# A change to a kernel

A Trainium2 kernel in Tile for eight cores. Each change is traced through the code before it is run; then its result is given, and at the end why.

## The inputs

From the reference program:

~~~python
D_MODEL = 1024
BATCH = 1
SEQ = 256
DEPTH = 2
N_SELF = DEPTH // 2
N_CROSS = DEPTH - N_SELF
N_DENSE = (DEPTH + 1) // 2
N_MOE = DEPTH // 2
CONV_WIDTH = 3
N_HEADS = 16
HEAD_DIM = D_MODEL // N_HEADS
BLOCK_Q = 128
D_FF = 2816
D_FF_EXPERT = 2816
N_EXPERTS = 8
TOP_K = 2
RMS_EPS = 1e-6
kernel_name = "yoco_shortconv_stickbreaking_moe"
_drawn_inputs = setup_float32
def setup_float32(seed: int = 0) -> dict:
    key = jax.random.key(0)
    ks = jax.random.split(key, 16)
    f32 = jnp.float32
    d = D_MODEL
    def nrm(k, shape, fan_in):
        return jax.random.normal(k, shape, f32) * (fan_in ** -0.5)
    def gain(k, shape):
        return 1.0 + 0.02 * jax.random.normal(k, shape, f32)
    return {
        "x": jax.random.normal(ks[0], (BATCH, SEQ, d), f32),
        "g_mix": gain(ks[1], (DEPTH, d)),
        "g_ffn": gain(ks[2], (DEPTH, d)),
        "g_final": gain(ks[3], (d,)),
        "a_w_in": nrm(ks[4], (N_SELF, d, 3 * d), d),
        "a_conv_w": nrm(ks[5], (N_SELF, CONV_WIDTH, d), CONV_WIDTH),
        "a_w_out": nrm(ks[6], (N_SELF, d, d), d),
        "g_kv": gain(ks[7], (d,)),
        "w_kv": nrm(ks[8], (d, 2 * d), d),
        "b_w_q": nrm(ks[9], (N_CROSS, d, d), d),
        "b_w_o": nrm(ks[10], (N_CROSS, d, d), d),
        "ffn_w_gu": nrm(ks[11], (N_DENSE, d, 2 * D_FF), d),
        "ffn_w_down": nrm(ks[12], (N_DENSE, D_FF, d), D_FF),
        "moe_w_router": nrm(ks[13], (N_MOE, d, N_EXPERTS), d),
        "moe_w_gu": nrm(ks[14], (N_MOE, N_EXPERTS, d, 2 * D_FF_EXPERT), d),
        "moe_w_down": nrm(ks[15], (N_MOE, N_EXPERTS, D_FF_EXPERT, d), D_FF_EXPERT),
    }
def setup_float32(seed=0):
    import zlib
    import numpy as np
    out = dict(_drawn_inputs(seed))
    spreads = {}
    factors = {}
    for name, (base, spread) in spreads.items():
        noise = np.random.default_rng([zlib.crc32(name.encode()), seed]).standard_normal(out[name].shape)
        drawn = base * np.exp(spread * noise) if base else spread * noise
        out[name] = __import__('jax').numpy.asarray(drawn.astype(out[name].dtype))
    for name, factor in factors.items():
        out[name] = (out[name] * factor).astype(out[name].dtype)
    return out
def setup_inputs():
    return {k: jnp.asarray(v).astype(jnp.bfloat16) for k, v in setup_float32(0).items()}
~~~

## The kernel

This version passes the check below. Lines that stand in the diff are not repeated here, as marked.

~~~python
import numpy as np
import concourse.bass as bass
from concourse import mybir
F32 = mybir.dt.float32
BF = mybir.dt.bfloat16
U32 = mybir.dt.uint32
AF = mybir.ActivationFunctionType
ALU = mybir.AluOpType
AX = mybir.AxisListType
# ... lines 10 to 17 stand in the diff
        "a_w_out": (None, None, CORES),
        "a_conv_w": (None, None, CORES),
        "b_w_q": (None, None, CORES),
        "b_w_o": (None, None, CORES),
        "ffn_w_down": (None, CORES, None),
        "moe_w_router": (None, CORES, None),
        "moe_w_gu": (None, CORES, None, None),
        "moe_w_down": (None, CORES, None, None),
        "g_ffn": (None, CORES),
    }
# ... lines 28 to 33 stand in the diff
        for e in range(9):
            selp[r * 9 + e, e] = 1.0
        selp[r * 9 + 8, 9:] = 1.0
    seld = nc.inline_tensor(selp, "selp")
    eid = nc.inline_tensor(
        np.repeat(np.arange(8, dtype=np.float32)[:, None], 128, 1)[:, :, None].copy(), "eid"
    )
    with (
        tc.sbuf_pool(name="w", bufs=1) as wp,
        tc.sbuf_pool(name="a", bufs=1) as ap,
        tc.sbuf_pool(name="rot", bufs=2) as rp,
# ... lines 45 to 51 stand in the diff
            return pq.tile([128, 512], F32, name=name, tag="aux", bufs=2)
        stream = []
        def wload(dst, src):
            d = nc.sync.dma_start(out=dst, in_=src)
            if len(stream) >= DEPTH:
                tc.add_manual_dep(d.ins, stream[-DEPTH].ins.name, sync_dep, reason="pace")
            stream.append(d)
# ... lines 59 to 84 stand in the diff
        for kk in range(2):
            wload(wout[:, kk * 4 : kk * 4 + 4, :], osrc[:, kk * 4 : kk * 4 + 4, :])
        wfg = wp.tile([128, 8, 2, 352], BF, name="wfg")
        fsrc = ins["ffn_w_gu"][0].rearrange("(k p) (t c) -> p k t c", p=128, t=2)
        for t in range(2):
            for kk in range(4):
                ks = slice(kk * 2, kk * 2 + 2)
                wload(wfg[:, ks, t, :], fsrc[:, ks, t, bass.ds(pid * 352, 352)])
        wfd = wp.tile([128, 3, 1024], BF, name="wfd")
        for kk in range(3):
            n = 96 if kk == 2 else 128
            wload(wfd[0:n, kk, :], ins["ffn_w_down"][0][kk * 128 : kk * 128 + n])
        wkv = wp.tile([128, 8, 2, 128], BF, name="wkv")
        ksrc = ins["w_kv"].rearrange("(k p) (t c) -> p k t c", p=128, t=2)
        wq = wp.tile([128, 8, 128], BF, name="wq")
        qsrc = ins["b_w_q"][0].rearrange("(k p) c -> p k c", p=128)
        wo = wp.tile([128, 8, 128], BF, name="wo")
        wosrc = ins["b_w_o"][0].rearrange("(k p) c -> p k c", p=128)
        for t in range(2):
            for kk in range(2):
                ks = slice(kk * 4, kk * 4 + 4)
                wload(wkv[:, ks, t, :], ksrc[:, ks, t, bass.ds(pid * 128, 128)])
        for w, s in ((wq, qsrc), (wo, wosrc)):
            for kk in range(2):
                ks = slice(kk * 4, kk * 4 + 4)
                wload(w[:, ks, :], s[:, ks, :])
        wr = ap.tile([128, 8], BF, name="wr")
        nc.scalar.dma_start(out=wr[:], in_=ins["moe_w_router"][0])
        gfb = ap.tile([128, 1024], BF, name="gfb")
        wload(gfb[:], ins["g_final"].rearrange("(o d) -> o d", o=1).broadcast_to([128, 1024]))
        gf1 = ap.tile([128, 128], BF, name="gf1")
        wload(gf1[:], ins["g_ffn"][1:2, :].broadcast_to([128, 128]))
        ecol = ap.tile([128, 1], F32, name="ecol")
        nc.sync.dma_start(out=ecol[:], in_=eid[bass.ds(pid, 1)].rearrange("o p f -> (o p) f"))
        sel = ap.tile([72, 137], F32, name="sel")
        nc.scalar.dma_start(out=sel[:], in_=seld[:, :])
        sel_l = sel[:, 0:9]
        sel_b = sel[:, 9:137]
        mgu = wp.tile([128, 8, 5632], BF, name="mgu")
        msrc = ins["moe_w_gu"][0, 0].rearrange("(k p) c -> p k c", p=128)
        for c in range(11):
            for t in range(2):
                c0 = t * 2816 + c * 256
                for kk in range(2):
# ... lines 129 to 142 stand in the diff
            nc.gpsimd.affine_select(
                out=t[:], in_=t[:], compare_op=op, fill=fill, base=base, pattern=[[step, 128]], channel_multiplier=cm
            )
            return t
        identb = tri("identb", BF, 0.0, 1.0, 0, 1, -1, ALU.is_equal)
# ... lines 148 to 155 stand in the diff
        nc.vector.memset(eps[:], 1e-6)
# ... lines 157 to 192 stand in the diff
            for k in range(8):
                nc.tensor.matmul(p[:, 0:256], win[:, k, t, :], hT[:, k, :], start=(k == 0), stop=(k == 7))
            pin.append(p)
            if t == 0:
                psb = aux("psb")
# ... lines 198 to 221 stand in the diff
            if stat is not None:
                st = rp.tile([72, 256], F32, name="strecv", tag="strecv")[0 : 8 * rows, :]
                bufs.append(st)
            with tc.collective(replica_groups=G, shared_outs=bufs, sems=len(bufs)) as cc:
                kw = dict(rearrange="R p S f -> S p R f") if a2a else dict(repeat="R p f -> S p R f")
# ... lines 227 to 232 stand in the diff
        def stat_row(name, xT):
            sq = ap.tile([128, 256], BF, name="sq", tag="sq")
            nc.scalar.activation(sq[:], xT, AF.Square)
            p = aux("pst")
            nc.tensor.matmul(p[0:1, 0:256], onesb[:, 0:1], sq[:], start=True, stop=True)
            st = ap.tile([9, 256], F32, name=name, tag="st", bufs=2)[0:1, :]
            nc.scalar.copy(st, p[0:1, 0:256])
            return st
        def bcast_rstd(name, lhsT, st):
            p = aux("pbc")
            nc.tensor.matmul(p[:, 0:256], lhsT, st, start=True, stop=True)
            rb = ap.tile([128, 256], F32, name=name, tag="rb", bufs=2)
            rstd_of(rb[:], p[:, 0:256])
            return rb
# ... lines 247 to 268 stand in the diff
            w = c1 - c0
            pg = psum("pg")
            for k in range(8):
                nc.tensor.matmul(pg[:w, 0:256], wfg[:, k, 0, c0:c1], h1[:, k, :], start=(k == 0), stop=(k == 7))
# ... lines 273 to 278 stand in the diff
            nc.vector.tensor_mul(g1[:w, :], pg[:w, 0:256], rb1[:w, :])
            nc.scalar.activation(sg[:w, :], g1[:w, :], AF.Silu)
            nc.vector.tensor_mul(u1[:w, :], pu[:w, 0:256], rb1[:w, :])
            nc.vector.tensor_mul(aT[:w, m, :], sg[:w, :], u1[:w, :])
        dpart = ap.tile([128, 8, 256], BF, name="dpart", tag="b4")
        for m2 in range(4):
            p = psum("pd")
            for i in range(2):
                m = m2 * 2 + i
                for k in range(3):
                    w = 96 if k == 2 else 128
                    nc.tensor.matmul(
                        p[:, i * 256 : (i + 1) * 256],
                        wfd[:w, k, m * 128 : (m + 1) * 128],
                        aT[:w, k, :],
                        start=(k == 0),
                        stop=(k == 2),
                    )
            dst = dpart[:, 2 * m2 : 2 * m2 + 2, :].rearrange("p a b -> p (a b)")
            if m2 % 2 == 0:
# ... lines 299 to 320 stand in the diff
            nc.tensor.transpose(ptt[:, j * 128 : (j + 1) * 128], x2T[:, j * 128 : (j + 1) * 128], identf[:])
        nc.vector.tensor_copy(x2t[:], ptt[:, 0:256])
        pk = psum("pk")
        for k in range(8):
            nc.tensor.matmul(pk[:, 0:256], wkv[:, k, 0, :], h2[:, k, :], start=(k == 0), stop=(k == 7))
        pqr = psum("pqr")
        for k in range(8):
            nc.tensor.matmul(pqr[:, 0:256], wq[:, k, :], h2[:, k, :], start=(k == 0), stop=(k == 7))
        rb2 = bcast_rstd("rb2", onesf[0:8, :], s2)
        ptk = aux("ptk")
        for j in range(2):
            nc.tensor.matmul(
                ptk[:, j : j + 1], s2[:, j * 128 : (j + 1) * 128], onesf[0:8, 0:1], start=True, stop=True
            )
        rt2 = ap.tile([128, 2], F32, name="rt2")
        rstd_of(rt2[:], ptk[:, 0:2])
        kT = ap.tile([128, 256], BF, name="kT")
        qT = ap.tile([128, 256], BF, name="qT")
        vv = ap.tile([128, 2, 128], BF, name="vv")
        nc.vector.tensor_mul(kT[:], pk[:, 0:256], rb2[:])
        nc.vector.scalar_tensor_tensor(qT[:], pqr[:, 0:256], 0.125, rb2[:], ALU.mult, ALU.mult)
        za, zb = [], []
        for h in range(2):
            sl = slice(h * 64, h * 64 + 64)
            z0 = psum("z0")
            z1 = psum("z1")
            nc.tensor.matmul(z0[:, 0:256], kT[sl, 0:128], qT[sl, :], start=True, stop=False)
            nc.tensor.matmul(z0[:, 0:128], identb[:], mask[:], start=False, stop=True)
            nc.tensor.matmul(z1[:, 0:128], kT[sl, 128:256], qT[sl, 128:256], start=True, stop=False)
            nc.tensor.matmul(z1[:, 0:128], identb[:], mask[:], start=False, stop=True)
            za.append(z0)
            zb.append(z1)
        pv = psum("pv")
        for j in range(2):
            for k in range(8):
                nc.tensor.matmul(
                    pv[:, j * 128 : (j + 1) * 128],
                    h2[:, k, j * 128 : (j + 1) * 128],
                    wkv[:, k, 1, :],
                    start=(k == 0),
                    stop=(k == 7),
                )
        sps = []
        for h in range(2):
            ab = ap.tile([128, 384], F32, name="ab", tag="ab", bufs=2)
            nc.scalar.activation(ab[:, 0:256], za[h][:, 0:256], AF.Abs)
            nc.scalar.activation(ab[:, 256:384], zb[h][:, 0:128], AF.Abs)
            nc.scalar.activation(ab[:], ab[:], AF.Exp, scale=-1.0)
            nc.scalar.activation(ab[:], ab[:], AF.Ln, bias=1.0)
            sp = ap.tile([128, 384], BF, name="sp", tag="sp", bufs=2)
            nc.vector.scalar_tensor_tensor(sp[:, 0:256], za[h][:, 0:256], 0.0, ab[:, 0:256], ALU.max, ALU.add)
            nc.vector.scalar_tensor_tensor(sp[:, 256:384], zb[h][:, 0:128], 0.0, ab[:, 256:384], ALU.max, ALU.add)
            sps.append(sp)
# ... lines 374 to 380 stand in the diff
            nc.tensor.matmul(
                za[h][:, 0:256], ntri[:], sp[:, 0:256], start=False, stop=True, skip_group_check=True
            )
            nc.tensor.matmul(
                za[h][:, 128:256], nones[:], sp[:, 256:384], start=False, stop=True, skip_group_check=True
            )
            nc.tensor.matmul(
                zb[h][:, 0:128], ntri[:], sp[:, 256:384], start=False, stop=True, skip_group_check=True
            )
            at = ap.tile([128, 384], BF, name="at", tag="at", bufs=2)
            nc.scalar.activation(at[:, 0:256], za[h][:, 0:256], AF.Exp)
            nc.scalar.activation(at[:, 256:384], zb[h][:, 0:128], AF.Exp)
            nc.tensor.matmul(po[sl, 0:256], vv[:, 0, sl], at[:, 0:256], start=True, stop=False)
            nc.tensor.matmul(po[sl, 128:256], vv[:, 1, sl], at[:, 256:384], start=False, stop=True)
        nc.vector.tensor_copy(omine[:], po[:, 0:256])
        oall, _ = exchange(omine[:])
        wl = ap.tile([128, 9], F32, name="wl")
        nc.vector.memset(wl[:], 0.0)
        nc.vector.tensor_copy(wl[:, 0:8], wr[:])
        on9 = ap.tile([128, 9], BF, name="on9")
        nc.vector.memset(on9[:], 0.0)
        nc.vector.memset(on9[:, 8:9], 1.0)
        p = psum("pwo")
        for k in range(8):
            nc.tensor.matmul(p[:, 0:256], wo[:, k, :], oall[:, k, :], start=(k == 0), stop=(k == 7))
        pt = psum("pwt")
        for j in range(2):
            for k in range(8):
                nc.tensor.matmul(
                    pt[:, j * 128 : (j + 1) * 128],
                    oall[:, k, j * 128 : (j + 1) * 128],
                    wo[:, k, :],
                    start=(k == 0),
                    stop=(k == 7),
                )
        x3T = ap.tile([128, 256], F32, name="x3T", tag="sg", bufs=2)
        nc.vector.tensor_add(x3T[:], p[:, 0:256], x2T[:])
# ... lines 418 to 427 stand in the diff
            gf1[:].unsqueeze(1).broadcast_to([128, 2, 128]),
            ALU.mult,
        )
        pl = aux("pl")
        nc.tensor.matmul(pl[0:9, 0:256], wl[:], x3f[:], start=True, stop=False)
        nc.tensor.matmul(pl[0:9, 0:256], on9[:], sq3[:], start=False, stop=True)
        st3 = ap.tile([9, 256], F32, name="st3", tag="st", bufs=2)
        nc.scalar.copy(st3[:], pl[0:9, 0:256])
        h3, s3 = exchange(x3g[:].rearrange("p j d -> p (j d)"), st3[:], 9)
        lg = ap.tile([128, 2, 9], F32, name="lg")
        pr = aux("pr")
        for j in range(2):
            nc.tensor.matmul(
                pr[:, j * 16 : j * 16 + 9], s3[:, j * 128 : (j + 1) * 128], sel_l, start=True, stop=True
            )
        nc.vector.tensor_copy(lg[:], pr[:, 0:32].rearrange("p (j e) -> p j e", j=2)[:, :, 0:9])
        rt3 = ap.tile([128, 2], F32, name="rt3")
        rstd_of(rt3[:], lg[:, :, 8])
        m8 = ap.tile([128, 2, 8], F32, name="m8")
        i8 = ap.tile([128, 2, 8], U32, name="i8")
        f8 = ap.tile([128, 2, 2], F32, name="f8")
        for j in range(2):
            nc.vector.max(m8[:, j, :], lg[:, j, 0:8])
            nc.vector.max_index(i8[:, j, :], m8[:, j, :], lg[:, j, 0:8])
        nc.vector.tensor_copy(f8[:], i8[:, :, 0:2])
        eq = ap.tile([128, 2, 2], F32, name="eq")
        nc.vector.tensor_scalar(eq[:], f8[:], ecol[:], None, ALU.is_equal)
        sel2 = ap.tile([128, 2], F32, name="sel2")
        nc.vector.tensor_add(sel2[:], eq[:, :, 0], eq[:, :, 1])
# ... lines 457 to 470 stand in the diff
            )
        dd = ap.tile([128, 2], F32, name="dd")
        nc.vector.tensor_sub(dd[:], m8[:, :, 1], m8[:, :, 0])
# ... lines 474 to 480 stand in the diff
        w2 = ap.tile([128, 2], F32, name="w2")
        nc.vector.tensor_mul(w2[:], ex[:], w1[:])
        gate = ap.tile([128, 2], F32, name="gate")
# ... lines 484 to 512 stand in the diff
            for i in range(2):
# ... lines 514 to 554 stand in the diff
        yr, _ = exchange(yp[:].rearrange("p s j d -> p s (j d)"), a2a=True)
        p = psum("px4")
        for k in range(8):
            nc.tensor.matmul(p[:, 0:256], identb[:], yr[:, k, :], start=(k == 0), stop=(k == 7))
        x4 = ap.tile([128, 256], F32, name="x4", tag="u1", bufs=2)
        nc.vector.tensor_add(x4[:], p[:, 0:256], x3t[:])
        pay = ap.tile([128, 130], F32, name="pay")
        nc.vector.tensor_copy(pay[:, 0:128].bitcast(BF), x4[:])
        for j in range(2):
            sqj = ap.tile([128, 128], F32, name="sqj", tag="sqj", bufs=2)
            nc.scalar.activation(
                sqj[:], x4[:, j * 128 : (j + 1) * 128], AF.Square, accum_out=pay[:, 128 + j : 129 + j]
            )
        fin, _ = exchange(pay[:], shape=(8, 130), dt=F32)
        sf = ap.tile([128, 2], F32, name="sf")
# ... lines 570 to 576 stand in the diff
                ot,
                fin[:, :, j * 64 : (j + 1) * 64].bitcast(BF),
                rf[:, j : j + 1],
                gfb[:].rearrange("p (r d) -> p r d", r=8),
                ALU.mult,
                ALU.mult,
            )
            nc.sync.dma_start(out=out[0, j * 128 : (j + 1) * 128, :], in_=ot.rearrange("p r d -> p (r d)"))
~~~

## The check

Each version is built for the chip and then run in the instruction-level simulator with its race detector on. The run must end, and the outputs must be finite and agree with the reference within bounds. A version can fail by a data race, a semaphore race, a deadlock, NaN or inf, wrong values, a read of memory that it has not written, or a refusal by the build. The simulator fills memory that was never written with NaN and refuses most reads of bytes that still belong to an earlier tile. Tile gives a tile its slot at its first write; tiles of one tag take their slots in the order in which the code first writes them, while other ready work may be reordered; a deadlock over slots is found when the kernel is built. The race detector takes semaphore waits and drains, with what follows from them, as order. Queue order serves between TensorE's matmuls and transposes, except in the row-tile case below; on another engine it does not order a compute instruction's write after an earlier compute instruction's read, whatever the distance. It also counts as data races, when nothing orders them, two engines on one PSUM bank and 32-partition quadrant, reads included; two matmuls from different row tiles of one tiling mode into one bank and quadrant; and two Pool instructions in which different Q7 cores both read or both write the same 16 partitions, the cores being counted from each operand's start partition. A wait on an engine's compute instruction covers its earlier compute instructions. Most reads of SBUF or PSUM bytes last written under another tensor's name are refused, padding included.

## Change 1, to the kernel above

~~~diff
--- before.py
+++ after.py
@@ -10,8 +10,7 @@
 CORES = ("core_a", "core_b", "hbm")
 G = [list(range(8))]
 NEG = -1.0e30
-CAP = 96
-DEPTH = 5
+DEPTH = 3
 LNEXP = "natural_log_exp_and_others"
 def input_shard_spec():
     return {
@@ -28,6 +27,7 @@
 def kernel(tc, ins, outs):
     nc = tc.nc
     out = outs[0]
+    nosync = mybir.DependencyInfo(mybir.DependencyClass.NoSync, mybir.DependencyReason.DATA)
     sync_dep = mybir.DependencyInfo(mybir.DependencyClass.Sync, mybir.DependencyReason.DATA)
     selp = np.zeros((72, 137), np.float32)
     for r in range(8):
@@ -45,7 +45,10 @@
         tc.psum_pool(name="ps", bufs=5) as pp,
         tc.psum_pool(name="ps2", bufs=1) as pq,
     ):
+        def table(name):
+            tc.keep_in_program_order(nc.scalar.preload_act_table_set(name))
         pid = nc.sync.partition_id()
+        pid_a = nc.scalar.partition_id()
         def psum(name):
             return pp.tile([128, 512], F32, name=name, tag="mm")
         def aux(name):
@@ -59,26 +62,35 @@
             return d
         x = ins["x"][0]
         xt = ap.tile([128, 2, 1024], BF, name="xt", tag="xt")
-        for j in range(2):
-            nc.sync.dma_start(out=xt[:, j, :], in_=x[j * 128 : (j + 1) * 128, :])
-        gst = ap.tile([32, 128], BF, name="gst")
-        nc.vector.memset(gst[:], 0.0)
-        nc.scalar.dma_start(out=gst[0:8, :], in_=ins["g_mix"][0].rearrange("(k p) -> k p", p=128))
-        nc.scalar.dma_start(out=gst[8:16, :], in_=ins["g_kv"].rearrange("(k p) -> k p", p=128))
-        nc.scalar.dma_start(out=gst[16:24, :], in_=ins["g_mix"][1].rearrange("(k p) -> k p", p=128))
-        nc.scalar.dma_start(out=gst[24:27, :], in_=ins["a_conv_w"][0])
-        nc.scalar.dma_start(out=gst[27:29, :], in_=ins["g_ffn"][:, :])
-        nc.scalar.preload_act_table_set(LNEXP)
+        nc.sync.dma_start(out=xt[:, 0, :], in_=x[0:128, :])
+        nc.scalar.dma_start(out=xt[:, 1, :], in_=x[128:256, :])
+        gst = ap.tile([24, 128], BF, name="gst")
+        nc.scalar.dma_start(out=gst[0:16, :], in_=ins["g_mix"].rearrange("l (k p) -> (l k) p", p=128))
+        nc.scalar.dma_start(out=gst[16:24, :], in_=ins["g_kv"].rearrange("(k p) -> k p", p=128))
+        table(LNEXP)
+        onesb = ap.tile([128, 128], BF, name="onesb")
+        nc.vector.memset(onesb[:], 1.0)
+        ones512 = onesb[:].unsqueeze(1).broadcast_to([128, 4, 128])
+        def warm(n):
+            d = pq.tile([128, 512], F32, name="warm", tag="warm")
+            for _ in range(n):
+                tc.keep_in_program_order(
+                    nc.tensor.matmul(d[:].rearrange("p (a b) -> p a b", a=4), onesb[:], ones512, start=True, stop=True)
+                )
+        warm(9)
         win = wp.tile([128, 8, 3, 128], BF, name="win")
         wsrc = ins["a_w_in"][0].rearrange("(k p) (t c) -> p k t c", p=128, t=3)
         for t in range(3):
             for kk in range(2):
                 ks = slice(kk * 4, kk * 4 + 4)
                 wload(win[:, ks, t, :], wsrc[:, ks, t, bass.ds(pid * 128, 128)])
+        gst2 = ap.tile([5, 128], BF, name="gst2")
+        nc.scalar.dma_start(out=gst2[0:3, :], in_=ins["a_conv_w"][0])
+        nc.scalar.dma_start(out=gst2[3:5, :], in_=ins["g_ffn"][:, :])
         xs = ap.tile([128, 2, 128], BF, name="xs")
-        nc.sync.dma_start(
+        nc.scalar.dma_start(
             out=xs[:],
-            in_=x.rearrange("(j p) d -> p j d", p=128)[:, :, bass.ds(pid * 128, 128)],
+            in_=x.rearrange("(j p) d -> p j d", p=128)[:, :, bass.ds(pid_a * 128, 128)],
         )
         wout = wp.tile([128, 8, 128], BF, name="wout")
         osrc = ins["a_w_out"][0].rearrange("(k p) c -> p k c", p=128)
@@ -129,14 +141,29 @@
                     ks = slice(kk * 4, kk * 4 + 4)
                     wload(mgu[:, ks, c0 : c0 + 256], msrc[:, ks, c0 : c0 + 256])
         dsrc = ins["moe_w_down"][0, 0].rearrange("(k p) c -> p k c", p=128)
-        mdn = [None] * 22
-        k0 = 0
-        for tag, n in (("md0", 4), ("md1", 4), ("md2", 3), ("wout", 1), ("win", 3), ("wfd", 3), ("wkv", 2), ("wq", 1), ("wo", 1)):
-            t = wp.tile([128, n, 1024], BF, name="mdn_" + tag, tag=tag)
-            for i in range(n):
-                wload(t[:, i, :], dsrc[:, k0 + i, :])
-                mdn[k0 + i] = t[:, i, :]
-            k0 += n
+        mdn = {}
+        for g, parts in enumerate(
+            ((("md0", 22),), (("md1", 22),), (("win", 12), ("wout", 4), ("wfd", 6)), (("wfd", 6), ("wkv", 8), ("wq", 4), ("wo", 4)))
+        ):
+            k0 = 0
+            for tag, n in parts:
+                if (g, tag) == (3, "wfd"):
+                    off = 6
+                else:
+                    off = 0
+                    t = wp.tile([128, 12 if tag == "wfd" else n, 256], BF, name="mdn_" + tag, tag=tag)
+                    if tag == "wfd":
+                        tfd = t
+                if tag == "wfd":
+                    t = tfd
+                i = 0
+                while i < n:
+                    m = min(n - i, 6 if n % 4 else 4)
+                    wload(t[:, off + i : off + i + m, :], dsrc[:, k0 + i : k0 + i + m, g * 256 : (g + 1) * 256])
+                    i += m
+                for i in range(n):
+                    mdn[g, k0 + i] = t[:, off + i, :]
+                k0 += n
         def tri(name, dt, fill, keep, base, cm, step, op):
             t = ap.tile([128, 128], dt, name=name)
             nc.gpsimd.memset(t[:], keep)
@@ -148,8 +175,6 @@
         identf = tri("identf", F32, 0.0, 1.0, 0, 1, -1, ALU.is_equal)
         onesf = ap.tile([128, 128], F32, name="onesf")
         nc.vector.memset(onesf[:], 1.0)
-        onesb = ap.tile([128, 128], BF, name="onesb")
-        nc.vector.memset(onesb[:], 1.0)
         nones = ap.tile([128, 128], BF, name="nones")
         nc.vector.memset(nones[:], -1.0)
         eps = ap.tile([128, 1], F32, name="eps")
@@ -157,36 +182,41 @@
         ntri = tri("ntri", BF, 0.0, -1.0, 0, 1, -1, ALU.is_ge)
         mask = tri("mask", BF, 0.0, NEG, 0, 1, -1, ALU.is_ge)
         utri = tri("utri", BF, 0.0, 1.0, 0, -1, 1, ALU.is_gt)
-        iot = ap.tile([128, CAP], F32, name="iot")
-        nc.gpsimd.iota(iot[:], pattern=[[1, CAP]], base=0, channel_multiplier=0, allow_small_or_imprecise_dtypes=True)
+        iot = ap.tile([128, 256], BF, name="iot")
+        nc.gpsimd.iota(iot[:], pattern=[[1, 256]], base=0, channel_multiplier=0, allow_small_or_imprecise_dtypes=True)
         def rstd_of(dst, ssq):
             n = dst.shape[0]
             nc.scalar.activation(dst, ssq, AF.Ln, scale=1.0 / 1024, bias=eps[:n, :])
             nc.scalar.activation(dst, dst, AF.Exp, scale=-0.5)
-        gps = pq.tile([128, 1024], BF, name="gps", tag="aux", bufs=2)
-        nc.tensor.transpose(gps[:, 0:32], gst[:], identb[0:32, 0:32])
-        gv = ap.tile([128, 32], F32, name="gv")
-        nc.vector.tensor_copy(gv[:], gps[:, 0:32])
         ssq0 = ap.tile([128, 2], F32, name="ssq0")
         junk = ap.tile([128, 1024], BF, name="junk", tag="ys")
         hT = ap.tile([128, 8, 256], BF, name="hT", tag="b4")
+        tps = []
         for j in range(2):
             tp = pp.tile([128, 8, 128], BF, name="tp", tag="mm")
             for k in range(8):
                 nc.tensor.transpose(tp[:, k, :], xt[:, j, k * 128 : (k + 1) * 128], identb[:])
-            js = slice(j * 128, (j + 1) * 128)
-            nc.vector.tensor_tensor(
-                hT[:, 0:5, js], tp[:, 0:5, :], gv[:, 0:5].unsqueeze(2).broadcast_to([128, 5, 128]), ALU.mult
-            )
-            for k in range(5, 8):
-                nc.scalar.mul(hT[:, k, js], tp[:, k, :], gv[:, k : k + 1])
+            tps.append(tp)
+        gps = pq.tile([128, 1024], BF, name="gps", tag="aux", bufs=2)
+        nc.tensor.transpose(gps[:, 0:24], gst[:], identb[0:24, 0:24])
+        gv = ap.tile([128, 24], F32, name="gv")
+        nc.vector.tensor_copy(gv[:], gps[:, 0:24])
+        for kh in range(2):
+            ks = slice(kh * 4, kh * 4 + 4)
+            for j in range(2):
+                nc.vector.tensor_tensor(
+                    hT[:, ks, j * 128 : (j + 1) * 128],
+                    tps[j][:, ks, :],
+                    gv[:, ks].unsqueeze(2).broadcast_to([128, 4, 128]),
+                    ALU.mult,
+                )
         for j in range(2):
             nc.scalar.activation(junk[:], xt[:, j, :], AF.Square, accum_out=ssq0[:, j : j + 1])
         rs0 = ap.tile([128, 2], F32, name="rs0")
         rstd_of(rs0[:], ssq0[:])
         dg = ap.tile([128, 2, 128], F32, name="dg", tag="dg")
         for j in range(2):
-            nc.gpsimd.tensor_scalar_mul(dg[:, j, :], identf[:], rs0[:, j : j + 1])
+            nc.scalar.mul(dg[:, j, :], identf[:], rs0[:, j : j + 1])
         pin = []
         for t in range(3):
             p = psum("pin")
@@ -198,24 +228,28 @@
                 nc.tensor.matmul(
                     psb[:, 0:256], onesf[:], dg[:].rearrange("p j t -> p (j t)"), start=True, stop=True
                 )
+                gps2 = pq.tile([128, 1024], BF, name="gps2", tag="aux", bufs=2)
+                nc.tensor.transpose(gps2[:, 0:5], gst2[:], identb[0:5, 0:5])
+                gv2 = ap.tile([128, 5], F32, name="gv2")
+                nc.scalar.copy(gv2[:], gps2[:, 0:5])
+        rbq = ap.tile([128, 256], F32, name="rbq", tag="g1", bufs=2)
+        nc.scalar.activation(rbq[:], psb[:, 0:256], AF.Square)
         rb0 = ap.tile([128, 256], F32, name="rb0", tag="rb", bufs=2)
         nc.scalar.copy(rb0[:], psb[:, 0:256])
-        rbq = ap.tile([128, 256], F32, name="rbq", tag="g1", bufs=2)
-        nc.gpsimd.tensor_mul(rbq[:], rb0[:], rb0[:])
         t1 = ap.tile([128, 256], F32, name="t1", tag="g1", bufs=2)
         u = ap.tile([128, 258], F32, name="u")
         nc.vector.memset(u[:, 0:2], 0.0)
         nc.vector.tensor_mul(t1[:], pin[0][:, 0:256], rbq[:])
         nc.vector.tensor_mul(u[:, 2:258], pin[1][:, 0:256], t1[:])
         cv = ap.tile([128, 256], F32, name="cv", tag="u1", bufs=2)
-        nc.vector.tensor_scalar_mul(cv[:], u[:, 2:258], gv[:, 26:27])
-        nc.vector.scalar_tensor_tensor(cv[:], u[:, 1:257], gv[:, 25:26], cv[:], ALU.mult, ALU.add)
-        nc.vector.scalar_tensor_tensor(cv[:], u[:, 0:256], gv[:, 24:25], cv[:], ALU.mult, ALU.add)
+        nc.vector.tensor_scalar_mul(cv[:], u[:, 2:258], gv2[:, 2:3])
+        nc.vector.scalar_tensor_tensor(cv[:], u[:, 1:257], gv2[:, 1:2], cv[:], ALU.mult, ALU.add)
+        nc.vector.scalar_tensor_tensor(cv[:], u[:, 0:256], gv2[:, 0:1], cv[:], ALU.mult, ALU.add)
         t3 = ap.tile([128, 256], F32, name="t3", tag="sg", bufs=2)
         nc.vector.tensor_mul(t3[:], pin[2][:, 0:256], rb0[:])
-        ym = ap.tile([128, 256], BF, name="ym")
+        ym = ap.tile([128, 256], BF, name="ym", tag="mine", bufs=2)
         nc.vector.tensor_mul(ym[:], cv[:], t3[:])
-        def exchange(mine, stat=None, rows=0, a2a=False, shape=(8, 256), dt=BF):
+        def exchange(mine, stat=None, rows=0, a2a=False, shape=(8, 256), dt=BF, nwarm=8):
             dst = rp.tile([128, *shape], dt, name="recv", tag="recv")
             bufs = [dst[:]]
             st = None
@@ -227,6 +261,7 @@
                 cc.remote_dma_broadcast_einops(dst[:], mine, remote_sem=cc.sems[0], **kw)
                 if stat is not None:
                     cc.remote_dma_broadcast_einops(st, stat, remote_sem=cc.sems[1], repeat="R p f -> S (R p) f")
+                warm(nwarm)
                 for s, b in zip(cc.sems, bufs):
                     cc.wait_inc(s, 16, acquire=[b])
             return dst, st
@@ -247,22 +282,20 @@
         yall, _ = exchange(ym[:])
         xres = ap.tile([128, 256], F32, name="xres", tag="xres")
         xg = ap.tile([128, 256], F32, name="xg", tag="xg")
-        tps = pq.tile([128, 1024], BF, name="tps", tag="aux", bufs=2)
-        for j in range(2):
-            nc.tensor.transpose(tps[:, j * 128 : (j + 1) * 128], xs[:, j, :], identb[:])
-        nc.scalar.copy(xres[:], tps[:, 0:256])
-        nc.scalar.mul(xg[:], tps[:, 0:256], gv[:, 27:28])
+        txs = pq.tile([128, 1024], BF, name="txs", tag="aux", bufs=2)
+        for j in range(2):
+            nc.tensor.transpose(txs[:, j * 128 : (j + 1) * 128], xs[:, j, :], identb[:])
+        nc.scalar.copy(xres[:], txs[:, 0:256])
+        nc.scalar.mul(xg[:], txs[:, 0:256], gv2[:, 3:4])
         p = psum("po")
         for k in range(8):
             nc.tensor.matmul(p[:, 0:256], wout[:, k, :], yall[:, k, :], start=(k == 0), stop=(k == 7))
-        x1g = ap.tile([128, 256], BF, name="x1g")
-        nc.vector.scalar_tensor_tensor(x1g[:], p[:, 0:256], gv[:, 27:28], xg[:], ALU.mult, ALU.add)
+        x1g = ap.tile([128, 256], BF, name="x1g", tag="mine", bufs=2)
+        nc.vector.scalar_tensor_tensor(x1g[:], p[:, 0:256], gv2[:, 3:4], xg[:], ALU.mult, ALU.add)
         x1T = ap.tile([128, 256], F32, name="x1T", tag="xT", bufs=2)
         nc.vector.tensor_add(x1T[:], p[:, 0:256], xres[:])
         st1 = stat_row("st1", x1T[:])
         h1, s1 = exchange(x1g[:], st1, 1)
-        rb1 = bcast_rstd("rb1", onesf[0:8, :], s1)
-        nc.scalar.preload_act_table_set("silu_and_others")
         aT = ap.tile([128, 3, 256], BF, name="aT", tag="aT")
         for m in range(3):
             c0, c1 = m * 128, min(352, m * 128 + 128)
@@ -273,6 +306,9 @@
             pu = psum("pu")
             for k in range(8):
                 nc.tensor.matmul(pu[:w, 0:256], wfg[:, k, 1, c0:c1], h1[:, k, :], start=(k == 0), stop=(k == 7))
+            if m == 0:
+                rb1 = bcast_rstd("rb1", onesf[0:8, :], s1)
+                table("silu_and_others")
             g1 = ap.tile([128, 256], F32, name="g1", tag="g1", bufs=2)
             sg = ap.tile([128, 256], F32, name="sg", tag="sg", bufs=2)
             u1 = ap.tile([128, 256], F32, name="u1", tag="u1", bufs=2)
@@ -299,22 +335,22 @@
                 nc.vector.tensor_copy(dst, p[:])
             else:
                 nc.scalar.copy(dst, p[:])
-        nc.scalar.preload_act_table_set(LNEXP)
+        table(LNEXP)
         dall, _ = exchange(dpart[:], a2a=True)
         p = psum("px2")
         for k in range(8):
             nc.tensor.matmul(p[:, 0:256], identb[:], dall[:, k, :], start=(k == 0), stop=(k == 7))
-        x2b = ap.tile([128, 256], BF, name="x2b")
+        x2b = ap.tile([128, 256], BF, name="x2b", tag="mine", bufs=2)
         nc.vector.tensor_add(x2b[:], p[:, 0:256], x1T[:])
         x2T = ap.tile([128, 256], F32, name="x2T", tag="xT", bufs=2)
         nc.vector.tensor_add(x2T[:], p[:, 0:256], x1T[:])
         st2 = stat_row("st2", x2T[:])
         for k in range(8):
-            nc.vector.tensor_scalar_mul(wkv[:, k], wkv[:, k], gv[:, 8 + k : 9 + k])
-            nc.vector.tensor_scalar_mul(wq[:, k], wq[:, k], gv[:, 16 + k : 17 + k])
+            nc.vector.tensor_scalar_mul(wkv[:, k], wkv[:, k], gv[:, 16 + k : 17 + k])
+            nc.vector.tensor_scalar_mul(wq[:, k], wq[:, k], gv[:, 8 + k : 9 + k])
         h2, s2 = exchange(x2b[:], st2, 1)
         x2g = ap.tile([128, 256], F32, name="x2g", tag="xg")
-        nc.vector.tensor_scalar_mul(x2g[:], x2T[:], gv[:, 28:29])
+        nc.vector.tensor_scalar_mul(x2g[:], x2T[:], gv2[:, 4:5])
         x2t = ap.tile([128, 256], F32, name="x2t", tag="xres")
         ptt = aux("ptt")
         for j in range(2):
@@ -374,7 +410,7 @@
         for j in range(2):
             nc.vector.tensor_scalar_mul(vv[:, j, :], pv[:, j * 128 : (j + 1) * 128], rt2[:, j : j + 1])
         po = aux("poh")
-        omine = ap.tile([128, 256], BF, name="omine")
+        omine = ap.tile([128, 256], BF, name="omine", tag="mine", bufs=2)
         for h in range(2):
             sl = slice(h * 64, h * 64 + 64)
             sp = sps[h]
@@ -418,10 +454,10 @@
         sq3 = ap.tile([128, 256], BF, name="sq3", tag="sq")
         nc.scalar.activation(sq3[:], x3T[:], AF.Square)
         x3f = ap.tile([128, 256], F32, name="x3f", tag="g1", bufs=2)
-        nc.vector.scalar_tensor_tensor(x3f[:], p[:, 0:256], gv[:, 28:29], x2g[:], ALU.mult, ALU.add)
+        nc.vector.scalar_tensor_tensor(x3f[:], p[:, 0:256], gv2[:, 4:5], x2g[:], ALU.mult, ALU.add)
         x3t = ap.tile([128, 256], F32, name="x3t")
         nc.vector.tensor_add(x3t[:], pt[:, 0:256], x2t[:])
-        x3g = ap.tile([128, 2, 128], BF, name="x3g")
+        x3g = ap.tile([128, 2, 128], BF, name="x3g", tag="mine", bufs=2)
         nc.vector.tensor_tensor(
             x3g[:],
             x3t[:].rearrange("p (j d) -> p j d", j=2),
@@ -457,14 +493,32 @@
         selb = ap.tile([128, 2], BF, name="selb")
         nc.vector.tensor_copy(selb[:], sel2[:])
         ppos = aux("ppos")
+        nc.tensor.matmul(ppos[:, 2:3], onesb[:], selb[:, 0:1], start=True, stop=False)
+        nc.tensor.matmul(ppos[:, 2:3], onesb[:], selb[:, 1:2], start=False, stop=True)
         nc.tensor.matmul(ppos[:, 0:1], utri[:], selb[:, 0:1], start=True, stop=True)
         nc.tensor.matmul(ppos[:, 1:2], utri[:], selb[:, 1:2], start=True, stop=False)
         nc.tensor.matmul(ppos[:, 1:2], onesb[:], selb[:, 0:1], start=False, stop=True)
+        cnt = ap.tile([1, 2], F32, name="cnt")
+        nc.vector.tensor_scalar(cnt[:, 0:1], ppos[0:1, 2:3], 64.0, None, ALU.max)
+        nc.vector.tensor_scalar(cnt[:, 1:2], ppos[0:1, 2:3], 128.5, 511.0, ALU.is_gt, ALU.mult)
+        nc.vector.tensor_scalar_add(cnt[:, 1:2], cnt[:, 1:2], 1.0)
+        cnti = ap.tile([1, 2], mybir.dt.int32, name="cnti")
+        nc.vector.tensor_copy(cnti[:], cnt[:])
+        n_pe = nc.tensor.value_load(cnti[0:1, 0:1], min_val=64, max_val=256)
+        o_pe = nc.tensor.value_load(cnti[0:1, 1:2], min_val=1, max_val=512)
+        n_dv = nc.vector.value_load(cnti[0:1, 0:1], min_val=64, max_val=256)
+        sr = [nc.tensor.shape_register(i) for i in range(2)]
+        ms = [nc.tensor.move_shape([sr[0]], [[(1, n_pe)]]), nc.tensor.move_shape([sr[1]], [[(1, o_pe)]])]
+        srd = nc.vector.shape_register(0)
+        msd = nc.vector.move_shape([srd], [[(1, n_dv)]])
+        def dmm(i, out, lhsT, rhs, **kw):
+            d = nc.tensor.matmul(out.shape_from_register(sr[i]), lhsT, rhs.shape_from_register(sr[i]), **kw)
+            tc.add_manual_dep(d.ins, ms[i].ins.name, nosync, reason="shape")
         pen = ap.tile([128, 2], F32, name="pen")
         nc.vector.tensor_scalar(pen[:], sel2[:], -4096.0, 4096.0, ALU.mult, ALU.add)
         pos = ap.tile([128, 2], F32, name="pos")
         nc.vector.tensor_add(pos[:], ppos[:, 0:2], pen[:])
-        Pm = ap.tile([128, 2, CAP], BF, name="Pm")
+        Pm = ap.tile([128, 2, 256], BF, name="Pm", tag="ab", bufs=2)
         for j in range(2):
             nc.vector.tensor_scalar(
                 Pm[:, j, :], iot[:], pos[:, j : j + 1], rt3[:, j : j + 1], ALU.is_equal, ALU.mult
@@ -474,7 +528,7 @@
         nc.vector.tensor_mul(dd[:], dd[:], rt3[:])
         ex = ap.tile([128, 2], F32, name="ex")
         nc.scalar.activation(ex[:], dd[:], AF.Exp)
-        nc.scalar.preload_act_table_set("silu_and_others")
+        table("silu_and_others")
         w1 = ap.tile([128, 2], F32, name="w1")
         nc.vector.tensor_scalar_add(w1[:], ex[:], 1.0)
         nc.vector.reciprocal(w1[:], w1[:])
@@ -484,29 +538,30 @@
         nc.vector.tensor_mul(gate[:], eq[:, :, 0], w1[:])
         nc.vector.tensor_mul(w2[:], eq[:, :, 1], w2[:])
         nc.vector.tensor_add(gate[:], gate[:], w2[:])
-        hs = ap.tile([128, 8, CAP], BF, name="hs", tag="aT")
-        for r2 in range(2):
+        hs = ap.tile([128, 8, 256], BF, name="hs", tag="xt")
+        for r2 in range(4):
             pgt = psum("pgt")
-            for r in range(4):
+            for r in range(2):
                 for j in range(2):
-                    nc.tensor.matmul(
-                        pgt[:, r * CAP : (r + 1) * CAP],
-                        h3[:, r2 * 4 + r, j * 128 : (j + 1) * 128],
+                    dmm(
+                        0,
+                        pgt[:, r * 256 : (r + 1) * 256],
+                        h3[:, r2 * 2 + r, j * 128 : (j + 1) * 128],
                         Pm[:, j, :],
                         start=(j == 0),
                         stop=(j == 1),
                     )
-            dst = hs[:, r2 * 4 : r2 * 4 + 4, :].rearrange("p a b -> p (a b)")
-            if r2 == 0:
-                nc.vector.tensor_copy(dst, pgt[:, 0 : 4 * CAP])
+            dst = hs[:, r2 * 2 : r2 * 2 + 2, :].rearrange("p a b -> p (a b)")
+            if r2 % 2 == 0:
+                nc.vector.tensor_copy(dst, pgt[:])
             else:
-                nc.scalar.copy(dst, pgt[:, 0 : 4 * CAP])
-        PG = ap.tile([128, 2, CAP], BF, name="PG")
+                nc.scalar.copy(dst, pgt[:])
+        PG = ap.tile([128, 2, 256], BF, name="PG", tag="ab", bufs=2)
         for j in range(2):
             nc.vector.tensor_scalar(
                 PG[:, j, :], iot[:], pos[:, j : j + 1], gate[:, j : j + 1], ALU.is_equal, ALU.mult
             )
-        ea = ap.tile([128, 22, CAP], BF, name="ea")
+        ea = wp.tile([128, 22, 256], BF, name="ea", tag="wfg")
         for mm in range(0, 22, 2):
             pg = psum("pg")
             pu = psum("pu")
@@ -514,41 +569,82 @@
                 m = mm + i
                 for p, o in ((pg, 0), (pu, 2816)):
                     for k in range(8):
-                        nc.tensor.matmul(
-                            p[:, i * CAP : (i + 1) * CAP],
+                        dmm(
+                            0,
+                            p[:, i * 256 : (i + 1) * 256],
                             mgu[:, k, o + m * 128 : o + (m + 1) * 128],
                             hs[:, k, :],
                             start=(k == 0),
                             stop=(k == 7),
                         )
-            sg = ap.tile([128, 256], F32, name="sg", tag="sg", bufs=2)
-            nc.scalar.activation(sg[:, 0 : 2 * CAP], pg[:, 0 : 2 * CAP], AF.Silu)
-            nc.vector.tensor_mul(
-                ea[:, mm : mm + 2, :].rearrange("p a b -> p (a b)"), pu[:, 0 : 2 * CAP], sg[:, 0 : 2 * CAP]
-            )
+            sg = ap.tile([128, 512], BF, name="sgm", tag="sg", bufs=2)
+            nc.scalar.activation(sg[:], pg[:], AF.Silu)
+            nc.vector.tensor_mul(ea[:, mm : mm + 2, :].rearrange("p a b -> p (a b)"), pu[:], sg[:])
         pgT = pq.tile([128, 1024], BF, name="pgT", tag="aux", bufs=2)
-        for j in range(2):
-            nc.tensor.transpose(pgT[:CAP, j * 128 : (j + 1) * 128], PG[:, j, :], identb[:])
-        PGT = ap.tile([CAP, 2, 128], BF, name="PGT")
-        nc.vector.tensor_copy(PGT[:].rearrange("p a b -> p (a b)"), pgT[:CAP, 0:256])
-        py = [psum("py0"), psum("py1")]
-        for k in range(22):
-            for n in range(2):
+        for h in range(2):
+            for j in range(2):
+                nc.tensor.transpose(
+                    pgT[:, h * 256 + j * 128 : h * 256 + (j + 1) * 128], PG[:, j, h * 128 : (h + 1) * 128], identb[:]
+                )
+        PGT = ap.tile([128, 2, 256], BF, name="PGT")
+        nc.vector.tensor_copy(PGT[:].rearrange("p a b -> p (a b)"), pgT[:, 0:512])
+        table(LNEXP)
+        yT = ap.tile([128, 8, 256], BF, name="yT", tag="b4")
+        nc.gpsimd.memset(yT[:], 0.0)
+        py = {}
+        def down(db, k0, k1):
+            if k0 == 0:
+                py[db] = psum("py")
+            for k in range(k0, k1):
+                dmm(
+                    0,
+                    py[db][:, 0:256],
+                    mdn[db // 2, k][:, (db % 2) * 128 : (db % 2) * 128 + 128],
+                    ea[:, k, :],
+                    start=(k == 0),
+                    stop=(k == 21),
+                )
+            if k1 == 22:
+                d = nc.vector.tensor_copy(
+                    yT[:, db, :].shape_from_register(srd), py[db][:, 0:256].shape_from_register(srd)
+                )
+                tc.add_manual_dep(d.ins, msd.ins.name, nosync, reason="shape")
+        ys = ap.tile([128, 2, 1024], BF, name="ys", tag="ys")
+        def turn(n):
+            tp = pq.tile([128, 2, 4, 128], BF, name="tpy", tag="aux", bufs=2)
+            for i in range(4):
+                for h in range(2):
+                    nc.tensor.transpose(tp[:, h, i, :], yT[:, n * 4 + i, h * 128 : (h + 1) * 128], identb[:])
+            nc.vector.tensor_copy(ys[:, 0, n * 512 : n * 512 + 512], tp[:, 0].rearrange("p a b -> p (a b)"))
+            nc.scalar.copy(ys[:, 1, n * 512 : n * 512 + 512], tp[:, 1].rearrange("p a b -> p (a b)"))
+        for db in range(3):
+            down(db, 0, 20)
+        for db in range(3):
+            down(db, 20, 22)
+        for db in range(3, 6):
+            down(db, 0, 22)
+        turn(0)
+        for db in range(6, 8):
+            down(db, 0, 22)
+        turn(1)
+        yp = ap.tile([128, 8, 2, 128], BF, name="yp", tag="xt")
+        for n in range(2):
+            for j in range(2):
+                p = psum("pc")
                 nc.tensor.matmul(
-                    py[n][:CAP, :], ea[:, k, :], mdn[k][:, n * 512 : (n + 1) * 512], start=(k == 0), stop=(k == 21)
-                )
-        nc.scalar.preload_act_table_set(LNEXP)
-        ys = ap.tile([CAP, 2, 512], BF, name="ys", tag="ys")
-        nc.vector.tensor_copy(ys[:, 0, :], py[0][:CAP, :])
-        nc.scalar.copy(ys[:, 1, :], py[1][:CAP, :])
-        yp = ap.tile([128, 8, 2, 128], BF, name="yp", tag="b4")
-        for j in range(2):
-            for n in range(2):
-                p = psum("pc")
-                nc.tensor.matmul(p[:], PGT[:, j, :], ys[:, n, :], start=True, stop=True)
+                    p[:], PGT[:, 0, j * 128 : (j + 1) * 128], ys[:, 0, n * 512 : n * 512 + 512], start=True, stop=False
+                )
+                dmm(
+                    1,
+                    p[:],
+                    PGT[:, 1, j * 128 : (j + 1) * 128],
+                    ys[:, 1, n * 512 : n * 512 + 512],
+                    start=False,
+                    stop=True,
+                )
                 dst = yp[:, n * 4 : n * 4 + 4, j, :]
                 src = p[:].rearrange("p (a b) -> p a b", a=4)
-                if n == 0:
+                if j == 0:
                     nc.vector.tensor_copy(dst, src)
                 else:
                     nc.scalar.copy(dst, src)
@@ -570,7 +666,7 @@
         nc.vector.tensor_reduce(sf[:], fin[:, :, 128:130].rearrange("p r j -> p j r"), AX.X, ALU.add)
         rf = ap.tile([128, 2], F32, name="rf")
         rstd_of(rf[:], sf[:])
-        ot2 = ap.tile([128, 2, 8, 128], BF, name="ot2", tag="xt")
+        ot2 = ap.tile([128, 2, 8, 128], BF, name="ot2", tag="b4")
         for j in range(2):
             ot = ot2[:, j]
             nc.vector.scalar_tensor_tensor(
~~~

### Trace

1. Hunks in order.
 - DEPTH 5 to 3; CAP removed; `nosync` added.
 - `table()` and `pid_a` added.
 - `gst` becomes 24 rows and `gst2` 5 rows; `onesb` moves up. `warm` takes one bank in pool ps2.
 - `xs` moves to the scalar queue.
 - `mdn` is relaid into column groups of 256 (tags md0, md1, win, wout, wfd, wkv, wq, wo).
 - `iot` becomes [128,256] BF. `hT` is scaled in k halves; `gps2`/`gv2` go to tag aux.
 - `rbq` is computed by ScalarE; tag "mine" gets bufs 2; `warm` runs inside `exchange`.
 - `rb1` moves after the first pg/pu. `gv` columns are renumbered.
 - MoE: a third `ppos` column, `cnt`, value loads, shape registers, `dmm`; Pm/PG in tag ab, `hs` in xt, `ea` in wfg.
 - The down projection is transposed: `yT` in b4, `turn`, `yp` in xt, `ot2` in b4.

2. Gains. `"l (k p) -> (l k) p"` puts g_mix[0] in rows 0-7 and g_mix[1] in rows 8-15; g_kv fills 16-23. Uses: `gv[:, ks]` covers 0-7, `wkv` takes `16 + k`, `wq` takes `8 + k`. In `gst2`, rows 0-2 are the conv weights and 3-4 are g_ffn; the conv uses 2, 1, 0 and the others use 3 and 4. All 24 and 5 rows are written, so the dropped memset leaves no hole.

3. PSUM banks: "mm" 5, "aux" 2, "warm" 1, total 8, which matches the 8 banks the Trainium skill states. Are too many mm tiles live? In the down part `py` 0, 1 and 2 are live together, three of five. `tps` holds two, and each `pin` step takes more only after the `hT` multiplies can run. In aux, `gps`, `psb`, `gps2` are written in that order; `gps` is read by the `gv` copy that precedes `hT`, so `gps2` can take its slot.

4. SBUF growth. md0 and md1 are 22*256*2 = 11264 bytes each, 22528 together, equal to the old 8192+8192+6144. `win` 12*512 = 6144, `wout` 2048, `wfd` 12*512 = 6144, `wkv` 4096, `wq`/`wo` 2048 keep their tag sizes. `ea` is 22*256*2 = 11264, equal to wfg's 8*2*352*2. The old separate `ea` (4224), Pm and PG (384 each) are gone; five 512-byte "mine" tiles became two. PGT grows 512 and iot 128. The sum shrinks.

5. `mdn` indices. Group 2: win 12, wout 4, wfd 6, total 22. Group 3: wfd offset 6 with 6, wkv 8, wq 4, wo 4, total 22. For n=22, `m` runs 6, 6, 6, 4; for n=6 it is 6; for n=12 it is 4. `mdn[db // 2, k]` with half `(db % 2) * 128` covers 1024 columns for db 0..7. Complete.

6. Slot order. xt: `xt`, `hs`, `yp`; `hs` is last read by the gate/up matmuls, before `yp`. b4: `hT`, `dpart`, `yT`, `ot2`, each last read before the next is written. ab: two `ab` tiles, then Pm, then PG; the `ab` readers (`sp`) precede. No cycle shows. The `table` and `keep_in_program_order` internals are not printed.

7. `ppos`. Column 2 closes before column 0 starts, and 0 before 1. A `start` clears the bank's bits, yet only finished groups are affected. DVE reads follow in dependency order. Sound.

8. Shape registers. `cnt` is max(count, 64) in column 0. In column 1 it is `is_gt 128.5` times 511 plus 1, so 1 or 512. The old code kept CAP 96 slots per expert and passed, so counts are about 256*2/8 = 64 on average and presumably at most 96. Thus n_pe is roughly 64 to 96 and o_pe is 1.

9. First trip of gather, r2=0. `pgt = psum("pgt")`; `dmm(0, pgt[:, r * 256 : (r + 1) * 256], ...)` with `out.shape_from_register(sr[i])`. With n=70, r=0 writes columns 0-69 and r=1 writes 256-325, for j=0 and j=1. Columns 70-255 and 326-511 get nothing under the name pgt. Next, `nc.vector.tensor_copy(dst, pgt[:])` reads all 512 columns. Does a line fill the remainder? There is no memset of `pgt`, and a `start` matmul clears bits, not data, over the bank, as the Trainium skill's PSUM page states. So about 372 of 512 columns hold what the bank held before.

10. What was there? The five mm slots earlier served, among others, `tp`, `pin`, `po`, `pg`, `pu`, `pd` (full 512 columns), `z0`, `pwo`, `pwt`. Columns 70-255 were last written under such names, for instance `pwo` over 0-255. This copy's read of bytes last written under another tensor's name is refused. The values would not be consumed, since later `dmm` calls take n columns of `hs`, but the read itself is what the check objects to.

11. Could the read be spared at r2=0? The count would need to be 256 on every core; the eight counts sum to at most 512, so that is impossible for all. It fails on at least six cores.

12. The same holds further on. `nc.scalar.activation(sg[:], pg[:], AF.Silu)` and `nc.vector.tensor_mul(... pu[:], sg[:])` read 512 columns where `dmm` wrote n per half, for mm = 0, 10 and 20 alike.

13. `yT`, by contrast: `nc.gpsimd.memset(yT[:], 0.0)` fills it, and the copy out of `py` uses `srd` with the same n, so `turn` reads only written bytes. The `dmm(1, ...)` onto `p[:]` adds one column to a bank that a full matmul already wrote. Both hold, which shows the filling was done for `yT` only.

14. Weighing. Slots, indices, gains and bank counts close. Whether a register-shaped write could count as covering its full static pattern is not shown; as the bytes fall, it does not. The first fault met is the `pgt[:]` copy, certain for any routing in which a core has fewer than 256 tokens. The forecast is a refused read of bytes belonging to an earlier PSUM tile.

Verdict before the run: it reads memory that it has not written, or goes out of bounds (chance of passing: 17 in 100).

### Result

The version read memory that it had not written, or went out of bounds.

~~~text
concourse.bass_interp.WorkerFailure: Worker process crashed during simulation: 1 (exit code 1), 2 (exit code 1), 3 (exit code 1), 4 (exit code 1), 5 (exit code 1), 6 (exit code 1), 7 (exit code 1), 8 (exit code 1)
Worker 1 raised RuntimeError: Attempt to read data for psum tensor pgt_880 (id: 48) accessed memory that's potentially conflicting with
- pd_527 (line 53, id: 25)
- z1_644 (line 53, id: 36)
(The other workers' errors are in this exception's `raised`, and on stderr.)
~~~

## Trying a fix

Steps 9 and 10 name this fault: `pgt_880` is read over all 512 columns, and bytes outside the `n_pe` columns per half still belong to `pd_527` and `z1_644`. Step 12 gives the same slip in `pg` and `pu`. All three need a fill.

~~~diff
--- before.py
+++ after.py
@@ -542,4 +542,5 @@
         for r2 in range(4):
             pgt = psum("pgt")
+            nc.vector.memset(pgt[:], 0.0)
             for r in range(2):
                 for j in range(2):
@@ -566,4 +567,6 @@
             pg = psum("pg")
             pu = psum("pu")
+            nc.vector.memset(pg[:], 0.0)
+            nc.vector.memset(pu[:], 0.0)
             for i in range(2):
                 m = mm + i
~~~

Each memset writes all 512 columns under the tile's own name, and a `start` matmul clears bits but keeps that data, so the full reads of `pgt`, `pg` and `pu` find zeros past the count. `hs` and `ea` get zeros there too. No bank is added. The memset becomes the first write, so the slot order moves to VectorE. The main risk is a fault hidden later, in the down projection's shaped copies or the `dmm(1, ...)` accumulation. Chance of passing: 68 in 100.

The patched version passed the check.

The run confirms that filling `pgt`, `pg` and `pu` lets the check pass; the patched version was not run on a chip. The patch keeps the register-length matmuls and quiets the check: the columns that it fills are skipped by every later register-length read of `hs` and `ea`, so by the printed code the outputs do not depend on the fill. It gives up some freedom: 26 memsets now stand between a bank's earlier readers and its matmuls. "All three need a fill" is false: a read cut to the written columns would also serve. The `pg`/`pu` memsets were not tested alone.

## Why change 1 failed

The deciding rule is the check's: most reads of bytes last written under another tensor's name are refused, and this copy's is one of them. The simulator's message reports such a read of `pgt_880`. Before the change the lengths agreed, since the matmuls wrote `CAP` columns per part and the copies read `pgt[:, 0 : 4 * CAP]`. On a chip the stale columns land in columns of `hs` and `ea` that later `dmm` calls skip, so the printed code suggests that only the checker objects.

The trace in hindsight. The forecast was right. Step 9 decided it: a register-length write against a 512-column read. Step 13's "The `dmm(1, ...)` onto `p[:]` adds one column" is too narrow: `o_pe` is 1 or 512, so it is one column only when the count is at most 128, which rests on step 8's guess. Step 11's "at least six cores" holds: eight counts that sum to at most 512 allow at most two of 256. Step 10's example `pwo` is not what worker 1's message names; it names `pd` and `z1`, and step 10's list leaves out `z1`. Step 8's bound of 96 was a guess from the old CAP; the cause needs only a count below 256. Step 14's doubt, whether a register-shaped write covers its static pattern, is settled for the check: it does not. Step 12's `pg`/`pu` reads follow from the same lines, and the patched version fills those banks too, but no run shows them failing by themselves. Step 6 calls the internals of `table` unprinted, but the diff prints `def table(name):`; only those of `keep_in_program_order` are not shown. Step 1 puts `gv2` under tag aux, which is false: of the two only `gps2` has that tag, and `gv2` is an SBUF tile. Step 4's sum leaves out tag `ys`, which grows from 2048 to 4096 bytes per partition; its conclusion that the sum shrinks still holds.

To carry over. When a matmul's length comes from a register, check that every reader of that PSUM tile reads no column past that length, or that something else wrote the remaining columns it reads under that tile's name.
